# A change to a kernel

A Trainium2 kernel in raw Bass. Each change is traced through the code before it is run; then its result is given, and at the end why.

## The inputs

From the reference program:

~~~python
D_MODEL = 2048
BATCH = 1
SEQ = 256
DEPTH = 1
DEC_BATCH = 8
DEC_SEQ = 4
PAST_LEN = 2048
PAGE_SIZE = 128
HEAD_DIM = 128
NSA_WIDTH = D_MODEL // 2
NSA_HEADS = NSA_WIDTH // HEAD_DIM
NSA_KV_HEADS = 2
HPG = NSA_HEADS // NSA_KV_HEADS
KV_WIDTH = NSA_KV_HEADS * HEAD_DIM
CMP_BLOCK = 32
CMP_STRIDE = 16
SEL_BLOCK = 64
N_SELECT = 16
WINDOW = 512
FORCE_BONUS = 1e4
SEL_QBLOCK = 32
WIN_QBLOCK = 128
RWKV_WIDTH = D_MODEL - NSA_WIDTH
RWKV_HEAD_DIM = 64
RWKV_HEADS = RWKV_WIDTH // RWKV_HEAD_DIM
DECAY_LORA = 64
ICLR_LORA = 64
GATE_LORA = 128
GN_EPS = 64e-5
MIX_WIDTH = NSA_WIDTH + RWKV_WIDTH
N_GROUPS = 4
EXPERTS_PER_GROUP = 8
N_EXPERTS = N_GROUPS * EXPERTS_PER_GROUP
EXPERT_TOP_K = 2
D_EXPERT = 512
MOE_BLOCK = 64
NORM_EPS = 1e-6
NEG_INF = -1e30
Q_OFF = 0
CMP_OFF = Q_OFF + NSA_WIDTH
SLC_OFF = CMP_OFF + 2 * KV_WIDTH
WIN_OFF = SLC_OFF + 2 * KV_WIDTH
RKV_OFF = WIN_OFF + 2 * KV_WIDTH
GATE_OFF = RKV_OFF + 3 * RWKV_WIDTH
IN_WIDTH = GATE_OFF + 3 * NSA_HEADS
~~~

The reference program's inputs, by name, type and shape:

~~~text
x_prompt: float32 [1, 256, 2048]
x_sample: float32 [8, 4, 2048]
c_prompt: float32 [1, 2048]
c_sample: float32 [8, 2048]
cache_cmp_kv: float32 [1, 160, 128, 2, 2, 128]
cache_slc_kv: float32 [1, 160, 128, 2, 2, 128]
page_table: int32 [8, 16]
state_win_kv: float32 [1, 8, 512, 2, 2, 128]
state_wkv: float32 [1, 8, 16, 64, 64]
state_shift: float32 [1, 8, 2048]
w_ada: float32 [1, 2048, 12288]
b_ada: float32 [1, 12288]
norm1: float32 [1, 2048]
w_in: float32 [1, 2048, 5656]
cmp_k_w1: float32 [1, 32, 128, 128]
cmp_k_pe: float32 [1, 32, 128]
cmp_k_w2: float32 [1, 128, 128]
cmp_v_w1: float32 [1, 32, 128, 128]
cmp_v_pe: float32 [1, 32, 128]
cmp_v_w2: float32 [1, 128, 128]
mu_rkv: float32 [1, 3072]
mu_wag: float32 [1, 3, 2048]
decay_w0: float32 [1, 1024]
decay_w1: float32 [1, 2048, 64]
decay_w2: float32 [1, 64, 1024]
iclr_a0: float32 [1, 1024]
iclr_a1: float32 [1, 2048, 64]
iclr_a2: float32 [1, 64, 1024]
gate_g1: float32 [1, 2048, 128]
gate_g2: float32 [1, 128, 1024]
k_k: float32 [1, 1024]
k_a: float32 [1, 1024]
r_k: float32 [1, 16, 64]
ln_x_w: float32 [1, 1024]
ln_x_b: float32 [1, 1024]
w_out: float32 [1, 2048, 2048]
norm2: float32 [1, 2048]
w_router_group: float32 [1, 2048, 4]
b_router_group: float32 [1, 4]
w_router_expert: float32 [1, 2048, 32]
b_router_expert: float32 [1, 32]
w_gate: float32 [1, 32, 2048, 512]
w_up: float32 [1, 32, 2048, 512]
w_down: float32 [1, 32, 512, 2048]
norm_f: float32 [2048]
~~~

## The kernel

This version passes the check below. Parts that the changes do not touch are left out, as marked.

~~~python
from contextlib import ExitStack
import concourse.bass as bass
from concourse import mybir
F32 = mybir.dt.float32
I32 = mybir.dt.int32
ALU = mybir.AluOpType
ACT = mybir.ActivationFunctionType
AX = mybir.AxisListType
P = 128
D = 2048
KT = D // P
TP = 256
# ... lines 13 to 39 left out
class Chain:
# ... lines 41 to 50 left out
    def leave(self, count):
        assert self.n == self.per, self.n
        self.base, self.n = self.start + count * self.per, 0
    def settle(self):
        self.base, self.n = self.base + self.n, 0
def persistent(nc, ctx):
# ... lines 57 to 61 left out
    k.bank = [ctx.enter_context(nc.psum_tensor(f"bank{i}", [P, 512], F32)) for i in range(8)]
    k.steps = Steps(k.sem("dve_step"))
    k.s_norm = [k.sem("norm_" + n) for n in ("squared", "summed", "rooted")]
    k.ident = k.sb("ident", [P, P])
    k.ones = k.sb("ones", [P, P])
# ... lines 67 to 75 left out
def phase_start(k, A):
# ... lines 77 to 82 left out
    with ExitStack() as c:
# ... lines 84 to 124 left out
        with nc.Block() as block:
# ... lines 126 to 219 left out
            def _(pool):
                pool.memset(k.ident[:, :], 0.0).then_inc(s_const, 1)
                pool.memset(k.ones[:, :], 1.0).then_inc(s_const, 1)
# ... lines 223 to 230 left out
                pool.affine_select(out=k.ident[:, :], in_=k.ident[:, :], compare_op=ALU.not_equal, fill=1.0,
# ... lines 232 to 237 left out
            def _(pe):
                pe.wait_ge(s_const, 10)
                pe.wait_ge(s_par, 16 * 13)
                pe.transpose(k.bank[0][:, 0:104], stage[0][0:104, :], k.ident[0:104, 0:104])
                pe.transpose(k.bank[0][:, 104:176], stage[1][0:72, :], k.ident[0:72, 0:72])
                pe.transpose(k.bank[0][:, 176:272], stage[2][0:96, :], k.ident[0:96, 0:96]).then_inc(s_parT, 1)
                pe.wait_ge(s_silu, 1)
                for t in range(KT):
                    ins = pe.transpose(k.bank[1][:, t * NC:(t + 1) * NC], c_act[:, t * P:(t + 1) * P],
                                       k.ident[0:NC, 0:NC])
                ins.then_inc(s_cT, 1)
                pe.wait_ge(s_ready, 3)
                def pe_bias():
# ... lines 251 to 253 left out
                    for i in range(2):
                        ins = pe.transpose(k.bank[6][:, i * CB:(i + 1) * CB], pe_rows[:, i, :], k.ident[0:CB, 0:CB])
# ... lines 256 to 264 left out
                    for i in range(2):
                        ins = pe.matmul(k.bank[6][:, i:i + 1], bias_part[:, i * P:(i + 1) * P], k.ones[:, 0:1], start=True, stop=True)
# ... lines 267 to 282 left out
                def pages(b, lo, hi):
                    for pg in range(lo, hi):
# ... lines 285 to 288 left out
                        for j in range(4):
                            ins = pe.transpose(k.bank[2 + pg % 2][:, j * P:(j + 1) * P],
                                               raw[pg // PG][:, pg % PG, j * P:(j + 1) * P], k.ident[:, :])
# ... lines 292 to 335 left out
            def _(dve):
# ... lines 337 to 343 left out
                dve.tensor_reduce(k.stack[:, :], k.ident[:, :].rearrange("p (j m) -> p m j", j=4), AX.X, ALU.add).then_inc(s_ready, 1)
# ... lines 345 to 402 left out
def phase_norm1(k, A):
    nc = k.nc
    Q = 4
    tmp = k.rkvT[:, 0:KT, 0:NT]
    with ExitStack() as c:
# ... lines 408 to 411 left out
        with nc.Block() as block:
# ... lines 413 to 424 left out
            def _(pe):
                def summed(t):
                    pe.wait_ge(s_q, t + 1)
                    return pe.matmul(k.bank[4][:, 0:NT], k.ones[:, :], tmp[:, t, :], start=(t == 0), stop=(t == KT - 1))
                for i in range(3):
                    pe.wait_ge(k.s_x[i], (16, 16, 32)[i])
                for t in range(KT):
                    if t >= 4:
                        pe.wait_ge(s_c, t - 3)
                    for i in range(3):
                        ins = pe.transpose(k.bank[t % 4][:, i * P:(i + 1) * P], k.x_in[i][:, t * P:(t + 1) * P], k.ident[:, :])
# ... lines 436 to 442 left out
            def _(act):
# ... lines 444 to 450 left out
                for t in range(KT):
                    act.wait_ge(s_n, t // Q + 1)
                    act.activation(k.hT[:, t, 0:TP], tmp[:, t, 0:TP], ACT.Identity, bias=k.mod[:, t, 0:1], scale=g[:, t, 0:1])
            @block.vector
            def _(dve):
# ... lines 456 to 464 left out
                for q in range(KT // Q):
                    tiles = slice(q * Q, (q + 1) * Q)
                    dve.tensor_tensor(tmp[:, tiles, :], k.xT[:, tiles, :], rstd[:, :].unsqueeze(1).to_broadcast([P, Q, NT]),
                                      ALU.mult).then_inc(s_n, 1)
                dve.wait_ge(s_n, KT // Q)
# ... lines 470 to 476 left out
def phase_in(k, A):
# ... lines 478 to 489 left out
    with ExitStack() as c:
        sb = lambda name, shape, dt=F32: k.sb(name, shape, dt, c)
        w, hT, bank = k.w_in, k.hT, k.bank
        wg = sb("w_in_gate", [P, KT, 32])
        low = [sb("low_wa", [P, NT]), sb("low_g", [P, NT])]
# ... lines 495 to 511 left out
        with nc.Block() as block:
# ... lines 513 to 536 left out
            def _(pe):
# ... lines 538 to 549 left out
                def last_turned():
                    pe.wait_ge(s_lc, 2)
                    for t in range(KT):
                        ins = pe.transpose(bank[4 + t // 4][0:NC, (t % 4) * P:(t % 4 + 1) * P], last[:, t, :], k.ident[:, :])
# ... lines 554 to 568 left out
                def high(m):
# ... lines 570 to 575 left out
                    pe.matmul(bank[4 + m % 4][:, 0:NT], w2[i][:, t * P:(t + 1) * P], low[i // 2][rows, :], start=True,
# ... lines 577 to 598 left out
                def branch_gates_turned():
                    pe.wait_ge(s_gc, 1)
                    for i, (at, n) in enumerate(ROWS):
                        ins = pe.matmul(bank[5][0:n, 32 * i:32 * i + 32], low[0][:, at:at + n], k.stack[:, :], start=True, stop=True)
                    ins.then_inc(s_g, 1)
                def states_turned():
# ... lines 605 to 608 left out
                    for pair in range(NB // 2):
                        for t in range(RT):
                            ins = pe.transpose(bank[2 * pair + t // 4][:, (t % 4) * P:(t % 4 + 1) * P],
                                               k.state_rows[pair][:, t * P:(t + 1) * P], k.ident[:, :])
# ... lines 613 to 634 left out
            def _(act):
# ... lines 636 to 638 left out
                def low_activated():
                    act.wait_ge(s_l, 2)
                    act.activation(low[0][0:64, :], bank[4][0:64, 0:NT], ACT.Tanh)
                    act.copy(low[0][64:128, :], bank[4][64:128, 0:NT]).then_inc(s_act, 1)
                    act.activation(low[1][:, :], bank[5][:, 0:NT], ACT.Sigmoid).then_inc(s_act, 1)
# ... lines 644 to 662 left out
                for j in range(N_T):
# ... lines 664 to 681 left out
                    elif j == 42:
                        act.wait_ge(s_g, 1)
                        act.copy(low[0][:, :], bank[4][:, 0:NT]).then_inc(s_gc, 1)
# ... lines 685 to 778 left out
                    if 25 <= j < 33:
                        normed(j - 25)
                    if 31 <= j < 39:
                        bonus(j - 31)
                for pair in range(NB // 2):
                    dve.wait_ge(s_turned, pair + 1)
                    dve.tensor_copy(k.s0[:, 4:8, 2 * pair:2 * pair + 2, :].rearrange("p t b i -> p t (b i)"),
                                    bank[2 * pair + 1][:, :].rearrange("p (t n) -> p t n", t=4)).then_inc(s_s0[1], 1)
HT = 16
CL = 32
N_CHUNK = TP // CL
def scan_buffers(k, c):
    sb = lambda name, shape, dt=F32: k.sb(name, shape, dt, c)
    k.masks = []
    for name in ("prompt", "sample"):
        m = Step()
        m.wide = [sb(f"m_{what}_{name}", [P, 4, CL]) for what in ("up", "low", "incl")]
        m.up, m.low, m.incl = (sb(f"m_{what}_{name}_rows", [P, CL]) for what in ("up", "low", "incl"))
        k.masks.append(m)
    k.rowb4, k.rowb, k.colb = sb("m_row4", [P, 4, NB]), sb("m_row", [P, NB]), sb("m_col", [P, NB, CL])
    k.s_masks, k.s_state_out = k.sem("h_masks"), k.sem("h_states_written")
def scan_masks(k, pool):
    n = [0]
    def select(m, in_, op, base, pattern, cm):
        pool.affine_select(out=m, in_=in_, compare_op=op, fill=0.0, base=base, pattern=pattern,
                           channel_multiplier=cm).then_inc(k.s_masks, 1)
        n[0] += 1
        pool.wait_ge(k.s_masks, n[0])
    for i, m in enumerate(k.masks):
        w = CL if i == 0 else TS
        blk = [P // w, w]
        for tile, op, s in zip(m.wide, (ALU.is_gt, ALU.is_gt, ALU.is_ge), (1, -1, 1)):
            t = tile[:, :, :].rearrange("p a t -> p (a t)")
            select(t, k.ones[:, :], op, 0, [[s, P]], -s)
            tb = t.rearrange("p (a t) -> p a t", t=w)
            if s == 1:
                select(tb, tb, ALU.is_ge, 0, [[-w, blk[0]], [0, w]], 1)
            else:
                select(tb, tb, ALU.is_ge, w - 1, [[w, blk[0]], [0, w]], -1)
    r4 = k.rowb4[:, :, :].rearrange("p a b -> p (a b)")
    select(r4, k.ones[:, 0:32], ALU.is_ge, 0, [[-TS, 32]], 1)
    select(r4, r4, ALU.is_ge, TS - 1, [[TS, 32]], -1)
    select(k.colb[:, :, :], k.ones[:, 0:CL].unsqueeze(1).to_broadcast([P, NB, CL]), ALU.is_ge, 0, [[-TS, NB], [1, CL]], 0)
    select(k.colb[:, :, :], k.colb[:, :, :], ALU.is_ge, TS - 1, [[TS, NB], [-1, CL]], 0)
def phase_scan(k, A):
    nc = k.nc
    with ExitStack() as c:
        sb = lambda name, shape, dt=F32: k.sb(name, shape, dt, c)
        Q = HT // 4
        LEV = 5
        d0, d1, pc = sb("decay_in", [P, RT, CL]), sb("decay_first", [P, RT, CL]), sb("decay_prod", [P, RT, CL])
        pinv, pprev = sb("decay_inv", [P, RT, CL]), sb("decay_prev", [P, RT, CL])
        bh, kh, vc = sb("bhat", [P, RT, CL]), sb("khat", [P, RT, CL]), sb("v_chunk", [P, RT, CL])
        pw = [sb(f"pow{i}", [P, 3, Q, CL]) for i in range(2)]
        sets = []
        for i in range(2):
            u = Step()
            u.ar = sb(f"ahat_rhat{i}", [P, 2, RT, CL])
            u.mk, u.pt = sb(f"MK{i}", [P, Q, CL]), sb(f"invT{i}", [P, Q, CL])
            u.rbk, u.rows = sb(f"RBK{i}", [P, Q, 2, CL]), sb(f"bkv_rows{i}", [P, 3, Q, 64])
            u.pend = sb(f"decay_end{i}", [P, RT])
            sets.append(u)
        x, sa = sb("X", [P, Q, 64]), sb("SA", [P, Q, 64])
        states, s0 = [sb(f"state{i}", [P, RT, 64]) for i in range(2)], k.s0
        ahm = k.a[:, :, :].rearrange("p a n -> p (a n)")[:, 0:RT * NB * CL].rearrange("p (t b c) -> p t b c", t=RT, b=NB)
        flat = lambda tile: k.rkvT[:, tile:tile + 7, :].rearrange("p a n -> p (a n)")[:, 0:Q * NB * 64]\
            .rearrange("p (q b i) -> p q b i", q=Q, b=NB)
        sam, vm = flat(0), flat(RT)
        x_rows = k.x_rows
        s_rd, s_pr, s_mk, s_rw = (k.scan_sem("h_" + n) for n in ("hats_ready", "products", "masked", "rows_copied"))
        s_lp, s_lv = k.scan_sem("h_level_pe"), k.scan_sem("h_level_dve")
        s_xp, s_xv, s_sp, s_sv = (k.scan_sem("h_" + n) for n in ("x_pe", "x_copied", "sa_pe", "sa_copied"))
        s_tp, s_tv, s_yp, s_ya = (k.scan_sem("h_" + n) for n in ("state_pe", "state_added", "y_pe", "y_copied"))
        s_ta = k.scan_sem("h_change_added")
        s_am = k.scan_sem("h_ahat_by_sample")
        s_fold, s_dp, s_dv = k.scan_sem("h_by_sample"), k.scan_sem("h_delta_pe"), k.scan_sem("h_delta_added")
        s_op, s_oa = k.scan_sem("h_out_turned"), k.scan_sem("h_out_copied")
        bank = k.bank
        u_of = lambda n: sets[n % 2]
        cols_of = lambda n: slice(n * CL, (n + 1) * CL) if n < N_CHUNK else slice(TP, NT)
# ... lines 859 to 865 stand in the diff
            def _(pe):
                def products(n):
                    u = u_of(n)
                    pe.wait_ge(s_rd, n + 1)
                    if n:
                        pe.wait_ge(s_rw, n)
                        pe.wait_ge(s_lv, LEV * n)
                    g = bank[0][:, :].rearrange("p (q m a t) -> p q m a t", q=Q, m=2, a=2)
                    for h in range(HT):
                        t, pb, q, rb = head(h)
                        pe.matmul(bank[1][rb, q * 64:(q + 1) * 64], vc[:, t, :], k.ident[:, pb], start=True, stop=True)
                    for h in range(HT):
# ... lines 878 to 892 stand in the diff
                        pe.wait_ge(s_lv, LEV * n + i)
                    if i < 4:
                        for h in range(HT):
                            _, _, q, rb = head(h)
                            ins = pe.matmul(bank[3][rb, q * CL:(q + 1) * CL], cur[rb, 1, q, :], cur[rb, 0, q, :], start=True, stop=True)
                    lo, hi = (1 if i < 3 else 2), (3 if i > 0 else 2)
                    for h in range(HT):
                        _, _, q, rb = head(h)
                        ins = pe.matmul(levels[rb, lo:hi, q, :], cur[rb, 0, q, :], cur[rb, lo:hi, q, :], start=True, stop=True)
                    ins.then_inc(s_lp, 1)
                def x_product(n):
                    u = u_of(n)
                    pe.wait_ge(s_rw, n + 1)
                    pe.wait_ge(s_mk, n + 1)
                    if n < N_CHUNK:
                        pe.wait_ge(s_tv, n + 1)
                    else:
                        pe.wait_ge(s_am, 1)
                    st = states[n % 2]
                    for h in range(HT):
                        _, _, q, rb = head(h)
                        pe.matmul(bank[6][rb, q * 64:(q + 1) * 64], u.mk[rb, q, :], u.rows[rb, 2, q, :], start=(h < 4), stop=False,
                                  skip_group_check=True)
                    for b in range(1 if n < N_CHUNK else NB):
                        for h in range(HT):
                            t, pb, q, rb = head(h)
                            a, s = (u.ar[pb, 0, t, :], st[pb, t, :]) if n < N_CHUNK else (ahm[pb, t, b, :], s0[pb, t, b, :])
                            ins = pe.matmul(bank[6][rb, q * 64:(q + 1) * 64], a, s, start=False, stop=True, skip_group_check=True)
                    ins.then_inc(s_xp, 1)
                def sa_product(n):
                    pe.wait_ge(s_lv, LEV * (n + 1))
                    pe.wait_ge(s_xv, n + 1)
                    for h in range(HT):
                        _, _, q, rb = head(h)
                        ins = pe.matmul(bank[6][rb, 256 + q * 64:256 + (q + 1) * 64], u_of(n).pt[rb, q, :], x[rb, q, :], start=True,
                                        stop=True)
                    ins.then_inc(s_sp, 1)
                def state_product(n):
                    u = u_of(n)
                    if n:
                        pe.wait_ge(s_ya, n)
                    for t in range(RT):
                        out = lambda pb: bank[YB[t % 2]][pb, P + t // 2 * 64:P + (t // 2 + 1) * 64]
                        for h in (2 * t, 2 * t + 1):
                            _, pb, q, rb = head(h)
                            pe.matmul(out(pb), u.rows[rb, 0, q, :], sa[rb, q, :], start=True, stop=False)
                        for h in (2 * t, 2 * t + 1):
                            _, pb, q, rb = head(h)
                            ins = pe.matmul(out(pb), u.rows[rb, 1, q, :], u.rows[rb, 2, q, :], start=False, stop=True)
                    ins.then_inc(s_tp, 1)
                def y_product(n):
                    u = u_of(n)
                    if n < N_CHUNK:
                        pe.wait_ge(s_ta, n + 1)
                    else:
                        pe.wait_ge(s_ya, n)
                    st = states[n % 2]
                    out = lambda t, pb, i, w: bank[YB[t % 2]][pb, t // 2 * CL + i:t // 2 * CL + i + w]
                    for i, src in enumerate((sa, u.rows[:, 2, :, :])):
                        for h in range(HT):
                            t, pb, q, rb = head(h)
                            pe.matmul(out(t, pb, 0, CL), src[rb, q, :], u.rbk[rb, q, i, :], start=(i == 0 and h < 4),
                                      stop=False, skip_group_check=True)
                    for b in range(1 if n < N_CHUNK else NB):
                        for h in range(HT):
                            t, pb, q, rb = head(h)
                            w = CL if n < N_CHUNK else TS
                            s = st[pb, t, :] if n < N_CHUNK else s0[pb, t, b, :]
                            ins = pe.matmul(out(t, pb, b * w, w), s, u.ar[pb, 1, t, b * w:(b + 1) * w],
                                            start=False, stop=True, skip_group_check=True)
                    ins.then_inc(s_yp, 1)
                products(0)
                for i in range(LEV):
                    level(0, i)
                for n in range(N_CHUNK + 1):
                    front = n < N_CHUNK
                    x_product(n)
                    if front:
                        products(n + 1)
                    sa_product(n)
# ... lines 973 to 982 left out
                u = u_of(N_CHUNK)
                pe.wait_ge(s_fold, 2)
                for t in range(RT):
                    if t >= 4:
                        pe.wait_ge(s_dv, t - 3)
                    for i, src in enumerate((sam, vm)):
                        for h in (2 * t, 2 * t + 1):
                            _, pb, q, rb = head(h)
                            ins = pe.matmul(bank[t % 4][pb, :], u.rows[rb, i, q, :], src[rb, q, :, :].rearrange("p b i -> p (b i)"),
                                            start=(i == 0), stop=(i == 1))
                    ins.then_inc(s_dp, 1)
                pe.wait_ge(s_ya, N_CHUNK + 1)
                for t in range(RT):
                    ins = pe.transpose(bank[4 + t // 4][0:64, (t % 4) * P:(t % 4 + 1) * P], states[0][:, t, :], k.ident[:, :])
                ins.then_inc(s_op, 1)
                pe.wait_ge(s_dv, RT)
                for pair in range(NB // 2):
                    at = (0, 2, 6, 0)[pair]
                    if pair == 3:
                        pe.wait_ge(s_oa, 4)
                    for t in range(RT):
                        ins = pe.transpose(bank[at + t // 4][:, (t % 4) * P:(t % 4 + 1) * P],
                                           s0[:, t, 2 * pair:2 * pair + 2, :].rearrange("p b i -> p (b i)"), k.ident[:, :])
                    ins.then_inc(s_op, 1)
            @block.scalar
            def _(act):
                def rows(n):
                    act.wait_ge(s_pr, n + 1)
                    fr = u_of(n).rows[:, :, :, :].rearrange("p m q i -> p (m q i)")
                    act.copy(fr[:, 512:768], bank[1][:, 0:256])
                    act.copy(fr[:, 0:512], bank[2][:, :]).then_inc(s_rw, 1)
                def y(n):
                    act.wait_ge(s_yp, n + 1)
                    for i in range(2):
                        ins = act.copy(k.y[:, i:RT:2, cols_of(n)], bank[YB[i]][:, 0:P].rearrange("p (t c) -> p t c", c=CL))
                    ins.then_inc(s_ya, 1)
                rows(0)
                for n in range(N_CHUNK + 1):
                    if n < N_CHUNK:
                        rows(n + 1)
                    y(n)
                act.wait_ge(s_op, 1)
                for i in range(2):
                    act.copy(x_rows[0:64, i * 512:(i + 1) * 512], bank[4 + i][0:64, :]).then_inc(s_oa, 1)
                for pair in range(NB // 2):
                    at = (0, 2, 6, 0)[pair]
                    act.wait_ge(s_op, 2 + pair)
                    for i in range(2):
                        act.copy(k.state_rows[pair][:, i * 512:(i + 1) * 512], bank[at + i][:, :]).then_inc(s_oa, 1)
            @block.vector
            def _(dve):
                step = k.steps.chain(dve)
                fl = lambda v: v[:, :, :].rearrange("p k t -> p (k t)")
                seg_of = lambda n: slice(0, CL, CL if n < N_CHUNK else TS)
                def decays(n):
                    cols, seg = cols_of(n), seg_of(n)
                    step(dve.tensor_scalar(d0[:, :, :], k.dec[:, :, cols], 1.0, None, ALU.mult))
                    dve.tensor_scalar(d1[:, :, seg], k.dec[:, :, cols][:, :, seg], 1.0, None, ALU.mult)
                    step(dve.memset(d0[:, :, seg], 0.0))
                    step(dve.tensor_tensor_scan(fl(pc), fl(d0), fl(d1), 0.0, ALU.mult, ALU.add))
                def inverse_decays(n):
                    step(dve.tensor_copy(fl(pprev)[:, 1:RT * CL], fl(pc)[:, 0:RT * CL - 1]))
                    dve.memset(pprev[:, :, seg_of(n)], 1.0)
                    step(dve.reciprocal(pinv[:, :, :], pc[:, :, :]))
                def hats(n):
                    cols = cols_of(n)
                    K, V = (k.rkvT[:, i * RT:(i + 1) * RT, cols] for i in (1, 2))
                    dve.tensor_copy(u_of(n).pend[:, :], pc[:, :, CL - 1:CL].rearrange("p k o -> p (k o)"))
                    dve.tensor_tensor(bh[:, :, :], k.a[:, :, cols], pinv[:, :, :], ALU.mult)
                    dve.tensor_tensor(kh[:, :, :], K, pinv[:, :, :], ALU.mult)
                    dve.tensor_scalar(vc[:, :, :], V, 1.0, None, ALU.mult)
                def ahat_rhat(n):
                    u, cols = u_of(n), cols_of(n)
                    if n >= 2:
                        dve.wait_ge(s_yp, n - 1)
                    dve.scalar_tensor_tensor(out=u.ar[:, 0, :, :], in0=k.kk[:, :, cols], scalar=-1.0, in1=pprev[:, :, :],
                                             op0=ALU.mult, op1=ALU.mult)
                    dve.tensor_tensor(u.ar[:, 1, :, :], k.rkvT[:, 0:RT, cols], pc[:, :, :], ALU.mult).then_inc(s_rd, 1)
                def masked(n):
                    u, m = u_of(n), k.masks[n == N_CHUNK]
# ... lines 1063 to 1069 stand in the diff
                        dve.tensor_tensor(u.rbk[:, :, i, :], g[:, :, i, 1, :], over_q(m.incl), ALU.mult)
                    dve.tensor_tensor(pw[1][:, 2, :, :], pw[0][:, 1, :, :], over_q(k.stack), ALU.add).then_inc(s_mk, 1)
                    dve.wait_ge(s_mk, n + 1)
                def level(n, i):
                    u, cur, nxt = u_of(n), pw[i % 2], pw[(i + 1) % 2]
                    dve.wait_ge(s_lp, LEV * n + i + 1)
                    fl3 = lambda v: v.rearrange("p q t -> p (q t)")
                    if i > 0:
                        sum_ = u.pt[:, :, :] if i == 4 else nxt[:, 2, :, :]
                        ins = dve.tensor_tensor(fl3(sum_), fl3(cur[:, 2, :, :]), bank[3][:, 2 * P:3 * P], ALU.add)
                    if i < 4:
                        w = 2 if i < 3 else 1
                        ins = dve.tensor_copy(nxt[:, 0:w, :, :].rearrange("p a q t -> p (a q t)"), bank[3][:, 0:w * P])
                    ins.then_inc(s_lv, 1)
                    dve.wait_ge(s_lv, LEV * n + i + 1)
                full = lambda v: v[:, :, :].rearrange("p q i -> p (q i)")
                dve.wait_ge(k.s_masks, 16)
                for m in k.masks:
                    for wide, narrow in zip(m.wide, (m.up, m.low, m.incl)):
                        dve.tensor_reduce(narrow[:, :], wide[:, :, :].rearrange("p a t -> p t a"), AX.X, ALU.add)
                dve.tensor_reduce(k.rowb[:, :], k.rowb4[:, :, :].rearrange("p a b -> p b a"), AX.X, ALU.add)
                dve.memset(k.router_bias[:, :], 0.0).then_inc(k.s_no_bias, 1)
                dve.memset(d1[:, :, :], 0.0)
                dve.memset(states[0][:, :, :], 0.0).then_inc(s_tv, 1)
                decays(0)
                inverse_decays(0)
                hats(0)
                ahat_rhat(0)
                masked(0)
                level(0, 0)
                decays(1)
                level(0, 1)
                inverse_decays(1)
                level(0, 2)
                hats(1)
                level(0, 3)
                ahat_rhat(1)
                level(0, 4)
                for n in range(N_CHUNK + 1):
                    front, prep = n < N_CHUNK, n + 2 <= N_CHUNK
                    dve.wait_ge(s_xp, n + 1)
                    dve.tensor_copy(full(x), bank[6][:, 0:256]).then_inc(s_xv, 1)
                    if front:
                        masked(n + 1)
                    dve.wait_ge(s_sp, n + 1)
                    dve.tensor_copy(full(sa), bank[6][:, 256:512]).then_inc(s_sv, 1)
                    if not front:
                        break
                    level(n + 1, 0)
                    if prep:
                        decays(n + 2)
                    elif n == N_CHUNK - 1:
                        dve.wait_ge(s_rd, N_CHUNK + 1)
                        for t in range(RT):
                            ins = dve.tensor_tensor(ahm[:, t, :, :], u_of(N_CHUNK).ar[:, 0, t, :].unsqueeze(1).to_broadcast([P, NB, CL]),
                                                    k.colb[:, :, :], ALU.mult)
                        ins.then_inc(s_am, 1)
                    dve.wait_ge(s_tp, n + 1)
                    new = states[(n + 1) % 2]
                    for i in range(2):
                        ins = dve.tensor_tensor(new[:, i:RT:2, :], states[n % 2][:, i:RT:2, :],
                                                bank[YB[i]][:, P:P + 256].rearrange("p (t i) -> p t i", i=64), ALU.add)
                    ins.then_inc(s_ta, 1)
                    dve.wait_ge(s_ta, n + 1)
                    dve.tensor_tensor(new[:, :, :], new[:, :, :], u_of(n).pend[:, :].unsqueeze(2).to_broadcast([P, RT, 64]),
                                      ALU.mult).then_inc(s_tv, 1)
                    level(n + 1, 1)
                    if prep:
                        inverse_decays(n + 2)
                    level(n + 1, 2)
                    if prep:
                        hats(n + 2)
                    level(n + 1, 3)
                    if prep:
                        ahat_rhat(n + 2)
                    level(n + 1, 4)
                dve.wait_ge(s_sv, N_CHUNK + 1)
                for i, (src, dst) in enumerate(((sa, sam), (u_of(N_CHUNK).rows[:, 2, :, :], vm))):
                    for q in range(Q):
                        ins = dve.tensor_tensor(dst[:, q, :, :], src[:, q, :].unsqueeze(1).to_broadcast([P, NB, 64]),
# ... lines 1150 to 1152 left out
                for t in range(RT):
# ... lines 1154 to 1156 left out
                    dve.tensor_tensor(s0[:, t, :, :], s0[:, t, :, :], pc[:, t, TS - 1:CL:TS].unsqueeze(2)
# ... lines 1158 to 1172 left out
def phase_groupnorm(k, A):
    nc = k.nc
    with ExitStack() as c:
# ... lines 1176 to 1181 left out
        with nc.Block() as block:
# ... lines 1183 to 1194 left out
            def _(pool):
                how = dict(compare_op=ALU.is_ge, fill=0.0)
                pool.affine_select(out=gather, in_=k.ones[:, :].rearrange("p (t h) -> p t h", t=RT), base=0,
# ... lines 1198 to 1201 left out
                pool.affine_select(out=spread, in_=k.ones[0:HT, :].unsqueeze(1).to_broadcast([HT, RT, P]), base=0,
# ... lines 1203 to 1215 left out
                pool.affine_select(out=k.over[:, :], in_=k.ones[0:NCS, 0:NSEL], compare_op=ALU.is_ge, fill=0.0,
# ... lines 1217 to 1248 left out
            def _(dve):
# ... lines 1250 to 1252 left out
                dve.scalar_tensor_tensor(out=centre, in0=k.headones[:, :], scalar=-1.0 / 64, in1=k.ident[:, :],
# ... lines 1254 to 1283 left out
def phase_rows(k, A, c):
# ... lines 1285 to 1289 left out
    with ExitStack() as own:
        w1, w2, NC2 = k.c_w1, k.c_w2, NT // CS + NCP
        part, both = k.sb("cp_part", [P, 2, P], F32, own), k.sb("cp_both", [P, NC2], F32, own)
# ... lines 1293 to 1296 left out
        with nc.Block() as block:
            @block.gpsimd
            def _(pool):
# ... lines 1300 to 1306 left out
                pool.affine_select(out=k.rowok[:, :], in_=k.ones[:, 0:1], compare_op=ALU.is_ge, fill=0.0, base=-(CB - 1),
# ... lines 1308 to 1311 left out
            def _(pe):
                def turned(m):
# ... lines 1314 to 1317 left out
                    for j in range(4):
                        ins = pe.transpose(k.bank[m % 6][0:n, j * P:(j + 1) * P],
                                           k.pT[:, CMP_T + 4 * q + j, at:at + n], k.ident[:, :])
# ... lines 1321 to 1358 left out
            def _(dve):
                step = k.steps.chain(dve)
                step(dve.memset(part[:, :, :], 0.0))
                step(dve.tensor_tensor(both[:, :], k.ident[:, 0:NC2], k.ident[:, 64:64 + NC2], ALU.add))
# ... lines 1363 to 1407 left out
def phase_attend_prompt(k, A):
    nc = k.nc
    with ExitStack() as c:
# ... lines 1411 to 1419 left out
        with nc.Block() as block:
# ... lines 1421 to 1429 left out
            def _(pool):
# ... lines 1431 to 1433 left out
                pool.affine_select(out=earlier_table(k),
                                   in_=k.ones[:, 0:1].unsqueeze(2).to_broadcast([P, NSEL, NSEL]),
# ... lines 1436 to 1438 left out
            def _(pe):
# ... lines 1440 to 1449 left out
                def turned(h):
                    for t in range(2):
                        pe.wait_ge(s_n, 2 * h + t + 1)
                        v = s_[h % 2][t]
                        pe.transpose(k.bank[7][0:NCP, t * P:(t + 1) * P], v[:, 0:NCP], k.ident[:, :])
                        for j in range(2 * NK[t] // P):
                            ins = pe.transpose(k.bank[4 + t][:, j * P:(j + 1) * P], v[:, 16 + j * P:16 + (j + 1) * P],
                                               k.ident[:, :])
# ... lines 1458 to 1644 left out
def phase_attend_samples(k, A):
    nc = k.nc
    with ExitStack() as c:
# ... lines 1648 to 1659 left out
        before = earlier_table(k)
# ... lines 1661 to 1681 left out
        with nc.Block() as block:
# ... lines 1683 to 1702 left out
            def _(pe):
                def turn_keys(n):
# ... lines 1705 to 1709 left out
                    for u in range(4):
                        m = 4 * n + u
                        for g in range(GROUPS):
# ... lines 1713 to 1716 left out
                            for i in range(4):
                                ins = pe.transpose(k.bank[x % K_BANKS][:, i * P:(i + 1) * P],
                                                   raw(n, u)[:, i, g * P:(g + 1) * P], k.ident[:, :])
# ... lines 1720 to 1728 left out
                def turn_probs(n):
                    pe.wait_ge(s_ex, n + 1)
                    for i in range(4):
                        ins = pe.transpose(turned[:, i * P:(i + 1) * P], s_[n % 2][:, i, :], k.ident[:, :])
# ... lines 1733 to 1755 left out
                def pre_turn(s):
                    pe.wait_ge(s_dve, 4 * s + NORMED)
                    pe.transpose(pre2[0:NCS, 0:P], s_c[:, :], k.ident[:, :])
                    for br in range(2):
                        ins = pe.transpose(pre2[0:NS, (1 + br) * P:(2 + br) * P], s_n[:, br, :], k.ident[:, :])
# ... lines 1761 to 1775 left out
                def final(s):
# ... lines 1777 to 1779 left out
                    for g in range(GROUPS):
                        ins = pe.transpose(pre2[:, g * P:(g + 1) * P], orow[:, g * P:(g + 1) * P], k.ident[:, :])
# ... lines 1782 to 1990 left out
def phase_out(k, A):
    nc = k.nc
    with ExitStack() as c:
# ... lines 1994 to 1998 left out
        with nc.Block() as block:
# ... lines 2000 to 2004 left out
            def _(pe):
# ... lines 2006 to 2016 left out
                pe.matmul(k.bank[4][:, 0:NT], k.ones[:, :], total[:, :], start=True, stop=False)
                pe.wait_ge(s_sq, KT)
                pe.matmul(k.bank[4][:, 0:NT], k.ones[:, :], sq[:, (KT - 1) % 2, :], start=False, stop=True)
# ... lines 2020 to 2059 left out
def phase_route(k, A):
    nc = k.nc
    with ExitStack() as c:
# ... lines 2063 to 2065 left out
        tri = sb("earlier", [P, P])
# ... lines 2067 to 2080 left out
        part, both = rstd, sb("both_halves", [P, NL])
        s_sd, s_gn, s_g, s_pr, s_sa, s_lp, s_pc, s_bo = (k.sem("r_" + n) for n in (
            "rooted", "group_normed", "gains_made", "prompt_scaled", "samples_scaled", "logit_parts", "parts_copied", "halves_made"))
        with nc.Block() as block:
# ... lines 2085 to 2088 left out
            def _(pool):
# ... lines 2090 to 2102 left out
                pool.affine_select(out=tri[:, :], in_=k.ones[:, :], compare_op=ALU.is_gt, fill=0.0, base=0,
                                   pattern=[[1, P]], channel_multiplier=-1).then_inc(s_i, 1)
            @block.tensor
            def _(pe):
# ... lines 2107 to 2116 left out
                for i, (at, r) in enumerate(ROWS):
                    pe.matmul(k.bank[1][0:r, 64 * i:64 * i + NL], k.ones[:, 0:r], bias[:, :], start=True, stop=False)
                    ins = pe.matmul(k.bank[1][0:r, 64 * i:64 * i + NL], part[:, at:at + r], both[:, :], start=False, stop=True)
                ins.then_inc(s_l, 1)
                def rows_turned(n):
# ... lines 2122 to 2125 left out
                    for j in range(4):
                        ins = pe.transpose(k.bank[4 + n % 4][0:r, j * P:(j + 1) * P], k.h2T[:, 4 * q + j, at:at + r],
                                           k.ident[:, :])
# ... lines 2129 to 2132 left out
                for i, (_, r) in enumerate(ROWS):
                    out = k.bank[3][0:r, i * NEXP:(i + 1) * NEXP]
                    for j in range(i):
                        pe.matmul(out, k.ones[:, 0:r], M[:, j, :], start=(j == 0), stop=False)
                    pe.matmul(out, tri[0:r, 0:r], M[0:r, i, :], start=(i == 0), stop=True)
                for i, (_, r) in enumerate(ROWS):
                    ins = pe.matmul(k.bank[2][:, 0:NEXP], k.ones[0:r, :], M[0:r, i, :], start=(i == 0),
# ... lines 2140 to 2172 left out
            def _(dve):
# ... lines 2174 to 2188 left out
                dve.tensor_tensor(both[:, :], k.ident[:, 0:NL], k.ident[:, 64:64 + NL], ALU.add).then_inc(s_bo, 1)
# ... lines 2190 to 2240 left out
                step(dve.tensor_copy(k.count[:, :], k.bank[2][:, 0:NEXP]))
def extra_blocks(k, dve, c):
# ... lines 2243 to 2251 left out
    cnt = k.count[:, :]
# ... lines 2253 to 2300 left out
def phase_moe(k, A):
    nc = k.nc
    with ExitStack() as c:
# ... lines 2304 to 2336 left out
        bank = k.bank
        XB = (7, 3)
        YB = ((5, 6), (3, 4))
# ... lines 2340 to 2360 left out
        with nc.Block() as block:
# ... lines 2362 to 2388 left out
            def _(pe):
# ... lines 2390 to 2408 left out
                def pick(m, fresh):
# ... lines 2410 to 2414 left out
                    for q in range(4):
# ... lines 2416 to 2419 left out
                        for j in range(4):
                            t = 4 * q + j
                            ins = pe.transpose(bank[XB[q % 2]][:, j * P:(j + 1) * P], rows[:, t * P:(t + 1) * P], k.ident[:, :])
# ... lines 2423 to 2441 left out
                def turn_hidden(n, b):
                    for cc in range(2):
                        ins = pe.transpose(bank[2][:, (2 * b + cc) * P:(2 * b + cc + 1) * P], h[:, b, cc * P:(cc + 1) * P],
                                           k.ident[:, :])
                    ins.then_inc(s_ht, 1)
                def down(n, b):
                    pe.wait_ge(s_htc, 2 * n + b + 1)
                    for f in range(4):
# ... lines 2450 to 2452 left out
                        for j in range(2):
                            for dh in range(2):
                                at = dh * (D // 2) + j * 512
                                ins = pe.matmul(bank[YB[b][j]][64 * dh:64 * dh + 64, :],
# ... lines 2457 to 2461 left out
                def turn(r, n, fresh, before, ahead):
# ... lines 2463 to 2473 left out
                    for b in range(2):
                        for i, (at, r) in enumerate(ROWS):
                            ins = pe.transpose(bank[WB[b]][:, at:at + r], give[0:r, i, b, :, :].rearrange("p a s -> p (a s)"),
                                               k.ident[0:r, 0:r])
# ... lines 2478 to 2497 left out
                def turned(r, hi, c):
# ... lines 2499 to 2505 left out
                    for t in range(4):
                        ins = pe.transpose(chunk_bank(c)[0:n, t * P:(t + 1) * P], k.acc[:, 4 * q + t, at:at + n], k.ident[:, :])
                    ins.then_inc(s_tt, 1)
                def last(r, hi):
                    def squares_summed(lo, to):
                        pe.wait_ge(s_sq, KT * r + to)
                        for i in range(lo, to):
                            j = 32 * (i % 4)
                            ins = pe.matmul(bank[7][j:j + 32, 0:NT], k.ones[:, 0:32], sq[:, i % 6, :], start=(i < 4), stop=(i >= KT - 4))
# ... lines 2515 to 2521 left out
                    for j, (at, n) in enumerate(ROWS):
                        ins = pe.matmul(bank[7][0:n, 300 + j:301 + j], total[:, at:at + n], k.ones[:, 0:1], start=True, stop=True)
# ... lines 2524 to 2545 left out
            def _(act):
# ... lines 2547 to 2551 left out
                def turn(r, n, fresh, before, ahead):
                    for b in range(2):
# ... lines 2554 to 2567 left out
                        for j in range(2):
                            act.copy(y[:, b, j * 512:(j + 1) * 512], bank[YB[b][j]][:, :]).then_inc(s_yc, 1)
# ... lines 2570 to 2685 left out
def step_kernel(nc, A):
    with ExitStack() as ctx:
# ... lines 2688 to 2748 left out
        k.count, k.onum, k.ef = k.sb("expert_tokens", [P, NEXP]), k.sb("extra_number", [P, N_OVER]), k.sb("expert_float", [P, N_BLK + 1])
# ... lines 2750 to 2798 left out
~~~

## The check

Each version is built for the chip and then run in the instruction-level simulator with its race detector on. The run must end, and the outputs must be finite and agree with the reference within bounds. A version can fail by a data race, a semaphore race, a deadlock, NaN or inf, wrong values, a read of memory that it has not written, or a refusal by the build. The simulator fills memory that was never written with NaN and refuses most reads of bytes that still belong to an earlier tile.

## Change 1, to the kernel above

~~~diff
--- before.py
+++ after.py
@@ -859,7 +859,7 @@
         def head(h):
             pb, rb = 64 * (h % 2), 64 * (h % 2) + 32 * (h // 2 % 2)
             return h // 2, slice(pb, pb + 64), h // 4, slice(rb, rb + 32)
-        LOW, YB = 256, (4, 7)
+        LOW, YB = 3 * P, (4, 7)
         levels = bank[3][:, 0:3 * P].rearrange("p (a q t) -> p a q t", a=3, q=Q)
         with nc.Block() as block:
             @block.tensor
@@ -878,15 +878,19 @@
                         t, pb, q, rb = head(h)
                         pe.matmul(g[rb, q, 0, :, :], bh[pb, t, :], u.ar[pb, :, t, :], start=True, stop=True)
                         pe.matmul(g[rb, q, 1, :, :], kh[pb, t, :], u.ar[pb, :, t, :], start=True, stop=True)
-                        pe.matmul(bank[5][rb, LOW + q * CL:LOW + (q + 1) * CL], u.ar[pb, 0, t, :], bh[pb, t, :], start=True, stop=True)
+                        pe.matmul(bank[3][rb, LOW + q * CL:LOW + (q + 1) * CL], u.ar[pb, 0, t, :], bh[pb, t, :], start=True, stop=True)
                     for i, src in enumerate((bh, kh)):
                         for h in range(HT):
                             t, pb, q, rb = head(h)
                             ins = pe.matmul(bank[2][rb, i * 256 + q * 64:i * 256 + (q + 1) * 64], src[pb, t, :], k.ident[pb, pb],
                                             start=True, stop=True)
                     ins.then_inc(s_pr, 1)
+                def keep_clock(count):
+                    for _ in range(count):
+                        pe.matmul(bank[5][:, 0:P], k.ident[:, :], k.ones[:, :], start=True, stop=True)
                 def level(n, i):
                     u, cur = u_of(n), pw[i % 2]
+                    keep_clock((2, 0, 0, 2, 1)[i])
                     if i == 0:
                         pe.wait_ge(s_mk, n + 1)
                     else:
@@ -1063,7 +1067,7 @@
                     dve.wait_ge(s_pr, n + 1)
                     g = bank[0][:, :].rearrange("p (q m a t) -> p q m a t", q=Q, m=2, a=2)
                     over_q = lambda v: v[:, :].unsqueeze(1).to_broadcast([P, Q, CL])
-                    dve.tensor_tensor(pw[0][:, 0, :, :], bank[5][:, LOW:LOW + P].rearrange("p (q t) -> p q t", q=Q), over_q(m.low), ALU.mult)
+                    dve.tensor_tensor(pw[0][:, 0, :, :], bank[3][:, LOW:LOW + P].rearrange("p (q t) -> p q t", q=Q), over_q(m.low), ALU.mult)
                     step(dve.tensor_tensor(pw[0][:, 1, :, :], g[:, :, 0, 0, :], over_q(m.up), ALU.mult))
                     dve.tensor_tensor(u.mk[:, :, :], g[:, :, 1, 0, :], over_q(m.up), ALU.mult)
                     for i in range(2):
~~~

### Trace

1. The diff, in order.
 - `LOW, YB = 256, (4, 7)` becomes `LOW, YB = 3 * P, (4, 7)`: LOW is column 384.
 - The low product in `products` moves from bank 5 to bank 3.
 - New `keep_clock(count)` writes `bank[5][:, 0:P]` from `k.ident` and `k.ones`, with no wait and no increment.
 - `level` calls it with count 2, 0, 0, 2, 1 before its wait.
 - `masked` reads the low product from bank 3.

2. Columns of bank 3. `levels = bank[3][:, 0:3 * P]` takes columns 0..383. The low product takes `LOW + q * CL` to `LOW + (q + 1) * CL`: q=0 gives 384..415, q=1 416..447, q=3 480..511. A bank holds 512 fp32, so nothing overlaps or spills. The read `LOW:LOW + P` is 384..511, the same 4 x 32 layout.

3. Can `products` hit bank 3 while VectorE still reads levels? `products(1)` waits `pe.wait_ge(s_lv, LEV * n)` = 5. The fifth increment is on level(0,4), whose add is the last read of bank 3 for that chunk, after a DVE wait on each earlier level. products(5) waits for 25 and products(8) for 40, which level(7,4) supplies. products(0) has no s_lv wait but follows s_rd 1. phase_in's last VectorE copies, of which pair 1 reads bank 3, come earlier on the VectorE queue than the s_rd increment. Closed.

4. Can PE write bank 3 while `masked(n)` reads it? After products(n), the next bank-3 writer is level(n,0), which waits `s_mk, n + 1`. That increment is on the last operation of `masked`; the low read is its first, with a `step` in between, on a VectorE queue the Trainium skill calls strict FIFO. Between the two on PE, for n=1, stands sa_product(0) on bank 6. The loop tail that calls the levels is left out, but each `level` carries its own wait.

5. Is the low product finished when read? It precedes the matmul carrying `s_pr`. The skill's PSUM page says matmuls start and complete in program order, so `s_pr >= n + 1` covers it.

6. Written bits. Does `start=True` of a low matmul break a group in bank 3? Every matmul there, low and level, is `start=True, stop=True`; nothing accumulates across them. The skill's PSUM page says start clears bits, not data, so neighbouring columns survive. The deltas' `start=(i == 0)` groups on `bank[t % 4]` come after all products.

7. Row tiles sharing a bank and quadrant. Low: h=0 has pb 0..63, rb 0..31; h=2 pb 0..63, rb 32..63; h=1 pb 64..127, rb 64..95; h=15 pb 64..127, rb 96..127. Each output quadrant is fed by its own 64-row half. Level matmuls go rb to rb. Could a level matmul on rows 32..63 meet a low matmul on rows 0..63 in quadrant 1? In one direction s_mk stands between them, in the other s_lv, both reached only after completion. Closed.

8. `keep_clock` in bank 5: who else uses it? The low product has gone. g is in bank 0, values in 1, rows in 2, levels in 3, X and SA in 6, y and state in 4 and 7. Deltas use 0..3. Only the final `bank[4 + t // 4]` transposes use bank 5 (t=4..7), read by ScalarE after `s_op >= 1`. They follow all level calls on PE, rewrite columns 0..511 of rows 0..63, and never accumulate. No reader is active during keep_clock: masked(n) now reads bank 3 while the two matmuls before level(n,0)'s wait run.

9. First keep_clock, in level(0,0), against phase_in's readers of bank 5: products(0) has waited for s_rd, and the block before has ended; previously products(0) wrote bank 5 at that same point. Later phases see these writes behind PE's later increments.

10. Operands. `k.ident` and `k.ones` are [128,128] F32, filled under `s_const`, on which PE waited for 10 in phase_start; the printed lines never rewrite them. Output is [128,128] F32, 512 bytes in one bank. Tuple index i runs 0..4 and has five entries. `for _ in range(count)` is local to the helper.

11. Semaphores: counts of s_lp, s_mk, s_pr and s_lv are unchanged, since keep_clock increments nothing and `ins` in `level` is assigned afterwards. No new cycle is possible.

12. Weighing: the riskiest access is the low product in bank 3, closed by `pe.wait_ge(s_lv, LEV * n)` before it and `pe.wait_ge(s_mk, n + 1)` after its read. The dummy bank has no concurrent reader. The unprinted loop tail leaves a small residue. The forecast is a pass.

Verdict before the run: it passes the check (chance of passing: 92 in 100).

### Result

The version passed the check. It also gave the right result on a Trainium2 chip.

## Why change 1 passed

A near version failed with a data race:

~~~text
PsumBankConflict: PSUM bank conflict (core 0): DVE READ(bank5) and the earlier PE WRITE(bank5) both use PSUM bank 5, partitions 0-31, and nothing orders them: the earlier instruction is PE instruction #2636 and engine DVE is only synchronized with PE instructions through #2634.
Prior Instruction I-4133 :  PE Matmult out=[dt.float32@bank5_set:[[512, 128], [1, 128]]] in=[dt.float32@sb_ones_set:[[128, 128], [1, 128]], dt.float32@sb_ident_set:[[128, 128], [1, 128]]] start_tensor_calc=True stop_tensor_calc=True tile_size=(128, 128) tile_position=(0, 0) 
[cut]
~~~

From that version to this one:

~~~diff
--- before.py
+++ after.py
@@ -860,5 +860,5 @@
             pb, rb = 64 * (h % 2), 64 * (h % 2) + 32 * (h // 2 % 2)
             return h // 2, slice(pb, pb + 64), h // 4, slice(rb, rb + 32)
-        LOW, YB = 256, (4, 7)
+        LOW, YB = 3 * P, (4, 7)
         levels = bank[3][:, 0:3 * P].rearrange("p (a q t) -> p a q t", a=3, q=Q)
         with nc.Block() as block:
@@ -879,5 +879,5 @@
                         pe.matmul(g[rb, q, 0, :, :], bh[pb, t, :], u.ar[pb, :, t, :], start=True, stop=True)
                         pe.matmul(g[rb, q, 1, :, :], kh[pb, t, :], u.ar[pb, :, t, :], start=True, stop=True)
-                        pe.matmul(bank[5][rb, LOW + q * CL:LOW + (q + 1) * CL], u.ar[pb, 0, t, :], bh[pb, t, :], start=True, stop=True)
+                        pe.matmul(bank[3][rb, LOW + q * CL:LOW + (q + 1) * CL], u.ar[pb, 0, t, :], bh[pb, t, :], start=True, stop=True)
                     for i, src in enumerate((bh, kh)):
                         for h in range(HT):
@@ -1068,5 +1068,5 @@
                     g = bank[0][:, :].rearrange("p (q m a t) -> p q m a t", q=Q, m=2, a=2)
                     over_q = lambda v: v[:, :].unsqueeze(1).to_broadcast([P, Q, CL])
-                    dve.tensor_tensor(pw[0][:, 0, :, :], bank[5][:, LOW:LOW + P].rearrange("p (q t) -> p q t", q=Q), over_q(m.low), ALU.mult)
+                    dve.tensor_tensor(pw[0][:, 0, :, :], bank[3][:, LOW:LOW + P].rearrange("p (q t) -> p q t", q=Q), over_q(m.low), ALU.mult)
                     step(dve.tensor_tensor(pw[0][:, 1, :, :], g[:, :, 0, 0, :], over_q(m.up), ALU.mult))
                     dve.tensor_tensor(u.mk[:, :, :], g[:, :, 1, 0, :], over_q(m.up), ALU.mult)
~~~

The place where this could most easily break is `keep_clock`. `level(n, 0)` calls it with count 2 before `pe.wait_ge(s_mk, n + 1)`, so for n=0 its two writes to `bank[5][:, 0:P]` can run as soon as `products(0)` has incremented `s_pr`. For a later n, `sa_product(n - 1)` stands between on PE, but its waits on `s_lv` and `s_xv` are for increments that VectorE makes before `masked(n)`. The `s_pr` increment also releases `masked(n)`, whose first operation reads the low product. Nothing orders the two.

In the near version that read was `bank[5][:, LOW:LOW + P]`, columns 256..383. The columns differ from 0..127, yet the message names a PE write and a DVE read in bank 5, with DVE ordered only through #2634 and the write at #2636. The write has the ones and ident operands of `keep_clock`. The reader is the low read of `masked`: the printed DVE code of the scan reads bank 5 nowhere else, and the repair, which only moves the low product out of bank 5, passes.

The deciding rule is in the message and the Trainium skill's PSUM page: two engines on one bank and quadrant need an order, whatever the columns.

Here the low product sits in `bank[3]` at 384..511, beside `levels` at 0..383. For n of 1 and more its writes follow `pe.wait_ge(s_lv, LEV * n)`; `products(0)` has no earlier level of the scan to wait for. Its read ends before `s_mk` releases the next level matmul. Bank 5 has no reader during the levels.

The trace in hindsight. The forecast was right. Step 8 decided it: bank 5 has lost its low product, so `masked(n)` reads bank 3 while the two unguarded matmuls run. Steps 3 and 4 close the new sharing of bank 3, with `s_lv` at 5, 25 and 40 and with `s_mk`. Step 12 ranks the bank 3 access as riskiest, while the near run shows the dummy write against that read as the sharper point; step 8 had covered it. Step 4's placing of sa_product(0) before level(1,0) rested on the left-out loop tail, though its conclusion needs only the wait inside `level`. The pass settles the doubt about that tail.

To carry over. When filler matmuls are placed before a wait, check that no other engine can be using any part of their PSUM bank in the same quadrants, whatever the columns; when data is moved out of that bank, recheck the waits around its new bank.
